# A change to a kernel

A Trainium2 kernel in raw Bass. Each change is traced through the code before it is run; then its result is given, and at the end why.

## The inputs

From the reference program:

~~~python
D_MODEL = 1024
BATCH = 1
SEQ = 256
DEPTH = 2
GRID_W = 64
D_GROUP = 256
N_GROUPS = 4
D_MIX = N_GROUPS * D_GROUP
HEAD_DIM = 64
CONV_A_WIDTH = 31
CONV_B_WIDTH = 3
SWA_Q_HEADS = D_GROUP // HEAD_DIM
SWA_KV_HEADS = 2
SWA_WINDOW = 128
SWA_BLOCK = 128
NA_HEADS = D_GROUP // HEAD_DIM
NA_KH_MAX = 8
NA_KW = 16
ROPE_THETA = 10000.0
EPS = 1e-6
NEG_INF = -1e30
SPLIT_SIZES = (
    D_GROUP, D_GROUP, D_GROUP,
    D_GROUP, D_GROUP, D_GROUP, D_GROUP,
    SWA_Q_HEADS * HEAD_DIM, SWA_KV_HEADS * HEAD_DIM,
    SWA_KV_HEADS * HEAD_DIM, D_GROUP,
    NA_HEADS * HEAD_DIM, NA_HEADS * HEAD_DIM,
    NA_HEADS * HEAD_DIM, D_GROUP,
)
D_IN = sum(SPLIT_SIZES)
D_MIX_2 = D_MODEL
FOX_WIDTH = D_MIX_2 // 4
DIL_WIDTH = D_MIX_2 // 4
HGRN_WIDTH = D_MIX_2 // 2
FOX_HEADS = FOX_WIDTH // HEAD_DIM
DIL_HEADS = DIL_WIDTH // HEAD_DIM
HGRN_EXPAND = 128
HGRN_HEADS = HGRN_WIDTH // HGRN_EXPAND
HGRN_VDIM = HGRN_WIDTH // HGRN_HEADS
HGRN_FDIM = HGRN_HEADS * HGRN_EXPAND
def setup_inputs(seed=0):
    out = dict(first_inputs(seed))
    for name, value in second_inputs(seed + 1).items():
        if name != "x":
            out[name + "_2"] = value
    return out
def setup_inputs(seed=0):
    import zlib
    import numpy as np
    out = dict(_drawn_inputs(seed))
    spreads = {}
    factors = {'conv_a_b': 4.641,
     'ln_a_g': 3.039,
     'ln_a_b': 8.0,
     'swa_sink': 8.0,
     'na_rpb': 5.955,
     'ffn1_norm_2': 4.644,
     'mix_norm_2': 4.104,
     'hgrn_lower_bounds_2': 31.968,
     'hgrn_out_norm_2': 22.678,
     'ffn2_norm_2': 5.581,
     'final_norm_2': 8.283}
    for name, (base, spread) in spreads.items():
        noise = np.random.default_rng([zlib.crc32(name.encode()), seed]).standard_normal(out[name].shape)
        drawn = base * np.exp(spread * noise) if base else spread * noise
        out[name] = jnp.asarray(drawn.astype(out[name].dtype))
    for name, factor in factors.items():
        out[name] = (out[name] * factor).astype(out[name].dtype)
    return out
~~~

## The kernel

This version passes the check below. Parts that the changes do not touch are left out, as marked.

~~~python
from contextlib import ExitStack
import numpy as np
import concourse.bass as bass
from concourse import mybir
F32 = mybir.dt.float32
F32R = mybir.dt.float32r
I32 = mybir.dt.int32
U8 = mybir.dt.uint8
ACT = mybir.ActivationFunctionType
ALU = mybir.AluOpType
X = mybir.AxisListType.X
P = 128
D = 1024
S = 256
KT = D // P
NT = S // P
DEPTH = 2
G = 256
HD = 64
NH = 4
# ... lines 21 to 23 left out
GRID_W = 64
GRID_ROWS = S // GRID_W
RPB_ROWS = 15
RPB_COLS = 31
NA_KW = 16
F = 2816
FT = F // P
RING = 3
# ... lines 32 to 37 left out
COLS_1 = {n: i * G for i, n in enumerate(
    ["a_u", "a_v", "a_z", "b_b", "b_c", "b_x", "b_z", "c_q", "c_kv", "c_z", "d_q", "d_k", "d_v", "d_z"])}
ORDER_1 = ["a_u", "a_v", "c_q", "c_kv", "d_q", "d_k", "d_v", "c_z", "d_z", "b_c", "b_x", "b_b", "b_z", "a_z"]
WOUT_1 = [2, 3, 1, 0]
FF_COL = 3 * G
COLS_2 = {"fq": 0, "fk": G, "fv": 2 * G, "dq": 3 * G + 4, "dk": 4 * G + 4, "dv": 5 * G + 4}
for _i, _n in enumerate(["hq0", "hq1", "hf0", "hf1", "hi0", "hi1", "hg0", "hg1"]):
# ... lines 45 to 50 stand in the diff
FFN = FT + FT // 2
LAYER_2 = 2 * FFN + NPROJ + NWOUT
BASE_2 = DEPTH * LAYER_1
SLOTS = BASE_2 + DEPTH * LAYER_2
FFN_TURNS = (FT // 2 - 1) // 2
# ... lines 56 to 67 left out
HORDER = [0, 2, 1, 3]
# ... lines 69 to 75 left out
NORMS = DEPTH + 3 * DEPTH
# ... lines 77 to 82 left out
A_CW, A_CB, A_LG, A_LB, A_BW, A_ROWS = 0, 62, 64, 66, 68, 74
B_HN, B_LB, B_ROWS = 0, 4, 8
# ... lines 85 to 93 left out
def constants():
# ... lines 95 to 97 left out
    for i in range(P):
# ... lines 99 to 106 left out
        elif d < 16:
# ... lines 108 to 122 left out
    for at, m in ((C_SWA, swa), (C_FOX, causal), (C_DIL, dil)):
        c[:, at:at + NT * S] = m.reshape(NT, P, S).transpose(1, 0, 2).reshape(P, NT * S)
# ... lines 125 to 142 left out
def stacks_kernel(nc, a, out):
    with ExitStack() as ctx:
# ... lines 145 to 148 left out
        def sem(name):
            return ctx.enter_context(nc.semaphore(name))
        w_raw = sb("w_raw", [P, RING, 2048])
# ... lines 152 to 166 left out
        kc = sb("kc", [P, 2, S])
# ... lines 168 to 175 left out
        rows = sb("rows", [P, 4, P])
        gT = sb("gT", [P, GAINS * KT])
        row_scale = sb("row_scale", [P, S])
        parA_all = sb("parA_all", [P, DEPTH, A_ROWS])
# ... lines 180 to 194 left out
        ffz, ffs = kc[0:FXR, 0, :], kc[0:FXR, 1, :]
# ... lines 196 to 218 left out
        padded = y_f[0:DEPTH * NH * RPB_ROWS, 0:2 * P].rearrange("n (a c) -> n a c", a=2)
        flip = rows[:, 3, :]
        pos_i = rows[:, 0:2, :].rearrange("p a b -> p (a b)").bitcast(I32)
        ROWS, TABLES, CONSTS = 16 * 2, 16 * 2, 16 * 6
        wide = psum("wide", [P, 4, 512])
        pj, mix, aux = wide[:, 0:2, :], wide[:, 2, :], wide[:, 3, :]
        big = psum("big", [P, 4, 512])
        scratch = nc.dram_tensor("rpb_rows", (DEPTH * NH * RPB_ROWS, 2, P), F32)
        shifted = nc.dram_tensor("rpb_shifted", (DEPTH * NH * RPB_ROWS, GRID_W, GRID_W), F32).ap()
# ... lines 228 to 231 left out
        pj_read = [sem("pj_read_even"), sem("pj_read_odd")]
        x_in = [sem("x_in_left"), sem("x_in_right")]
        ident_in, gain_rows_in = sem("ident_in"), sem("gain_rows_in")
        rows_in, table_in, swa_in, const_in = sem("rows_in"), sem("table_in"), sem("swa_in"), sem("const_in")
# ... lines 236 to 241 stand in the diff
        par_T = sem("par_T")
        par_ready = sem("par_ready")
        dve_chain = sem("dve_chain")
        act_chain = sem("act_chain")
        pool_chain = sem("pool_chain")
        setup_act, setup_dve = sem("setup_act"), sem("setup_dve")
        angles_ready, sines_ready = sem("angles_ready"), sem("sines_ready")
        x_block = sem("x_block")
# ... lines 250 to 300 left out
        def gain_of(n, kt):
            at = gain_row(n) * KT + kt
            return gT[:, at:at + 1]
# ... lines 304 to 307 left out
        def rows_of(w, l):
            return w.rearrange("l (k p) c -> p l k c", p=P)[:, l]
        block = ctx.enter_context(nc.Block())
        @block.sync
        def _(sp):
            def load(base, i, first, second):
                r = i % RING
                sp.wait_ge(lo_ready, base + i + 1)
                sp.sem_inc(sp_step, 1)
# ... lines 317 to 335 stand in the diff
                        :, bass.ds(l * (NH * RPB_ROWS) + (HORDER[s_] * RPB_ROWS + 7 - r), GRID_ROWS), :]
                    dst = na_bias[(r % 2) * GRID_W:(r % 2 + 1) * GRID_W, r // 2, s_, :]
                    sp.dma_start(dst.rearrange("p (a b) -> p a b", b=GRID_W), src).then_inc(bias_in, 16)
            def mixer(base, l, w_in, w_out, order, cols, wout):
                bias_at = 7 if l else 9
                for i, name in enumerate(order):
                    if base == 0 and i < 2:
                        continue
# ... lines 344 to 353 stand in the diff
                    dst = w_raw[:, (NPROJ + j) % RING, :].rearrange("p (k c) -> p k c", k=2)
                    load(base, NPROJ + j, (dst[:, 0], src[:, 2 * g]), (dst[:, 1], src[:, 2 * g + 1]))
            def ffn(base, l, wg, wu, wd):
                def gate_up(b, i, col):
                    dst = w_raw[:, i % RING, :].rearrange("p (k c) -> p k c", k=KT)
                    load(b, i, (dst[:, :, 0:P], rows_of(wg, l)[:, :, bass.ds(col, P)]),
                         (dst[:, :, P:G], rows_of(wu, l)[:, :, bass.ds(col, P)]))
                def down(b, i, tile):
                    dst = w_raw[:, i % RING, :].rearrange("p (k c) -> p k c", k=2)
                    src = wd.rearrange("l (k p) c -> p l k c", p=P)[:, l]
                    load(b, i, (dst[:, 0:1], src[:, bass.ds(tile, 1)]), (dst[:, 1:2], src[:, bass.ds(tile + 1, 1)]))
                gate_up(base, 0, 0)
                gate_up(base, 1, P)
                with sp.Fori(0, FFN_TURNS) as j:
# ... lines 368 to 375 left out
            for l in range(DEPTH):
                mixer(l * LAYER_1, l, a["w_in"], a["w_out"], ORDER_1, COLS_1, WOUT_1)
# ... lines 378 to 382 left out
            for r in range(RING - 1):
                sp.wait_ge(lo_ready, SLOTS + r + 1)
                sp.sem_inc(raw_in[r], 32)
            sp.wait_ge(out_left, 1)
            sp.dma_start(out[0, 0:P, 0:512], x[:, 0, 0:512]).then_inc(stored, 16)
            for t in range(NT):
                sp.wait_ge(out_right, t + 1)
                sp.dma_start(out[0, t * P:(t + 1) * P, 512:D], x[:, t, 512:D]).then_inc(stored, 16)
            sp.wait_ge(stored, 16 * 2 * NT)
        @block.scalar
        def _(act):
# ... lines 394 to 401 left out
            def round_hi(base, base3, i):
# ... lines 403 to 405 left out
                nc.scalar.activation(w_hi[:, r, :], w_raw[:, r, :], ACT.Copy).then_inc(hi_ready, 1)
# ... lines 407 to 423 left out
            def norm(n, base, base3):
                round_h(n, (0, 1))
                for t in range(NT):
                    act.wait_ge(x_block, n * 4 + 3 + t)
# ... lines 428 to 457 left out
            def into_ring(n, src, w):
                if n >= PROD_RING:
                    act.wait_ge(prod_used, n - PROD_RING + 1)
                nc.scalar.activation(fz[:, n % PROD_RING, :], src, ACT.Copy, scale=w).then_inc(prod_full, 1)
# ... lines 462 to 464 left out
            def second_key(l):
                act.wait_ge(aux_written, l * AUX_1 + 3)
                nc.scalar.activation(kc[:, 1, :], aux[:, 0:S], ACT.Copy).then_inc(aux_read, 1)
            def short_products(l):
                act.wait_ge(short_in, l + 1)
                for c in range(2):
                    w = [parA_all[:, l, A_BW + 2 * j + c:A_BW + 2 * j + c + 1] for j in range(TAPS_B)]
                    nc.scalar.activation(proj[:, ORDER_1.index("b_c"), c * S:(c + 1) * S], cb_in[:, c, 0:S], ACT.Copy,
# ... lines 473 to 475 left out
            def pt_copy(un, u, mx, keys=S):
                act.wait_ge(pt_written, un + u + 3)
                act.wait_ge(mix_written, mx + 1)
                dst, src = pT[:], big[:, 2:4, :].rearrange("p a b -> p (a b)")
                nc.scalar.activation(dst.rearrange("p (h k) -> p h k", k=S)[:, :, 0:keys],
                                     src.rearrange("p (h k) -> p h k", k=S)[:, :, 0:keys], ACT.Copy).then_inc(pt_read, 1)
# ... lines 482 to 485 left out
            def load_rest():
                act.wait_ge(par_T, 1)
                for dst, src in ((cst[:, C_FOX:NCONST], a["consts"][:, C_FOX:NCONST]), (pos_i, a["positions_2"][0].partition_broadcast(P)), (masks[:], a["masks"]),
                                 (flip, a["consts"][:, NCONST:NCONST + P]),
                                 (foxb_all[:], a["fox_forget_bias_2"]), (wff_all[:], a["wff"])):
                    act.dma_start(dst, src, allow_slow_non_contiguous=True).then_inc(const_in, 16)
            def half_hi(i, half):
                c = slice(half * 1024, (half + 1) * 1024)
                act.wait_ge(w_half[2 * i + half], 16)
# ... lines 495 to 501 stand in the diff
            half_hi(0, 0)
            act.wait_ge(gT_ready, 1)
            round_h(0, (0, 1))
            half_hi(1, 0)
# ... lines 506 to 508 left out
            for t in range(NT):
                act.wait_ge(x_block, 3 + t)
# ... lines 511 to 524 left out
            for l in range(DEPTH):
                base, base3, un = l * LAYER_1, l * (LAYER_1 // RING), l * 4
                gates = 0
                for i, name in enumerate(ORDER_1):
# ... lines 529 to 597 left out
            for l in range(DEPTH):
# ... lines 599 to 623 left out
                def bound_abs():
                    act.wait_ge(soft_used, l * 2 + 1)
                    for h in range(NH):
                        c = slice(h * S, (h + 1) * S)
                        ins = nc.scalar.activation(bound[:, c], fwd[:, c], ACT.Abs, bias=parB[:, B_C1 + h:B_C1 + h + 1])
                    ins.then_inc(fwd_read, 1)
                def bound_exp():
# ... lines 631 to 634 left out
                    for h in range(NH):
                        c = slice(h * S, (h + 1) * S)
# ... lines 637 to 658 left out
                def level_exp(lv):
# ... lines 660 to 662 left out
                    for side, src in ((1, fwd), (0, rev)):
                        ins = nc.scalar.activation(
                            ex.rearrange("p (n s h) -> p n s h", s=2, h=half_n)[:, :, side],
                            src.rearrange("p (n s h) -> p n s h", s=2, h=half_n)[:, :, side], ACT.Exp)
                    ins.then_inc(exp_ready, 1)
                def head_copy(t):
# ... lines 669 to 673 left out
                    act.sem_inc(aux_read, 1)
# ... lines 675 to 723 left out
            def last_squares(pos):
                t, c = LAST_ORDER[pos] % 2, slice(pos % 2 * 512, (pos % 2 + 1) * 512)
                act.wait_ge(x_block, NORMS * 4 + pos + 1)
# ... lines 727 to 740 left out
        def _(dve):
# ... lines 742 to 750 left out
            def split_lo(base, i):
                r = i % RING
                dve.wait_ge(hi_ready, base + i + 1)
                v.tensor_tensor(w_lo[:, r, :], w_raw[:, r, :], w_hi[:, r, :].bitcast(F32),
                                ALU.subtract).then_inc(lo_ready, 1)
            def split_y(src, kt, cols, ready, count):
                hi = y_hi[:, kt:kt + 2, cols] if src.shape[1] == 2 else y_hi[:, kt, cols]
                lo = y_lo[:, kt:kt + 2, cols] if src.shape[1] == 2 else y_lo[:, kt, cols]
                link(v.tensor_copy(hi, src))
                v.tensor_tensor(lo, src, hi.bitcast(F32), ALU.subtract).then_inc(ready, 1)
                dve.wait_ge(ready, count)
# ... lines 762 to 768 left out
            def add_to_x(section, b, sem_, count, factor):
                dve.wait_ge(sem_, count)
                xs = x[:, b % 2, (b // 2) * 512:(b // 2 + 1) * 512]
                v.scalar_tensor_tensor(out=xs, in0=big[:, b, :], scalar=factor, in1=xs,
                                       op0=ALU.mult, op1=ALU.add).then_inc(x_block, 1)
            def gained(t):
                v.tensor_tensor(x_gain[:, t, :], x[:, t, :], gain[:], ALU.mult).then_inc(x_gained, 1)
            def section_end(section, base, slots, factor, split):
# ... lines 777 to 783 left out
                if n == DEPTH:
                    dve.wait_ge(gain_in, 16)
                    dve.wait_ge(x_block, n * 4 + 4)
# ... lines 787 to 792 left out
            def copy_out(base, i, name, q):
                dve.wait_ge(slot_done, base + i + 4)
                if name == "c_kv":
                    v.tensor_tensor(proj[:, i, 0:S], pj[:, i % 2, 0:S], row_scale[:], ALU.mult)
                    for t in range(NT):
                        c = slice(S + t * P, S + (t + 1) * P)
# ... lines 799 to 804 left out
            def soft(un, u, bias, sink=None, keys=S):
# ... lines 806 to 815 left out
                if sink is not None:
# ... lines 817 to 820 left out
            def finish(un, u, has_sink):
# ... lines 822 to 826 left out
                dve.sem_inc(inv_ready, 1)
# ... lines 828 to 833 left out
                                sin.unsqueeze(1).to_broadcast(shape), ALU.mult).then_inc(aux_read, 1)
                link(v.tensor_tensor(out.rearrange(view, s=S), q.rearrange(view, s=S),
                                     cos.unsqueeze(1).to_broadcast(shape), ALU.mult))
                dve.wait_ge(aux_read, n + 2)
                v.tensor_tensor(out, out, tmp[:, 0:w], ALU.add).then_inc(qk_ready, 1)
# ... lines 839 to 844 stand in the diff
            for c in range(2):
                v.memset(conv_in[:, c, 0:PAD_A], 0.0)
# ... lines 847 to 855 stand in the diff
            v.tensor_tensor(gT[:, g2], gT[:, g2], gT[:, DEPTH * KT:(DEPTH + 1) * KT], ALU.mult).then_inc(gT_ready, 1)
            dve.sem_inc(aux_read, 1)
            def half_lo(i, half):
                c = slice(half * 1024, (half + 1) * 1024)
                dve.wait_ge(hi_ready if half else first_hi, i + 1)
                v.tensor_tensor(w_lo[:, i, c], w_raw[:, i, c], w_hi[:, i, c].bitcast(F32),
                                ALU.subtract).then_inc(lo_ready if half else first_lo, 1)
# ... lines 863 to 868 stand in the diff
            split_lo(0, 2)
            dve.wait_ge(par_T, 1)
            for l in range(DEPTH):
                v.tensor_copy(parA_all[:, l, :], mix[:, l * P:l * P + A_ROWS])
            link(v.tensor_copy(parB_all[:, :, 0:B_ROWS],
                               mix[:, 2 * P:2 * P + DEPTH * B_ROWS].rearrange("p (l c) -> p l c", l=DEPTH)))
# ... lines 875 to 910 left out
            for l in range(DEPTH):
# ... lines 912 to 918 left out
                def taps(j0, j1):
                    for j in range(j0, j1):
                        w = parA_all[:, l, A_CW + 2 * j:A_CW + 2 * j + 1]
                        src = conv_in[:, 0, j:j + S]
                        if j == 0:
                            link(v.tensor_scalar(conv_acc[:, 0], src, w, parA_all[:, l, A_CB:A_CB + 1], ALU.mult, ALU.add))
                        else:
                            link(v.scalar_tensor_tensor(out=conv_acc[:, 0], in0=src, scalar=w, in1=conv_acc[:, 0],
                                                        op0=ALU.mult, op1=ALU.add))
                gates = 0
                ix = {n: i for i, n in enumerate(ORDER_1)}
                two = "p (c s) -> p c s"
                def gated_y(u, kt):
                    n = step_aux()
                    g = proj[:, ix["c_z"] if u < 2 else ix["d_z"], :].rearrange(two, s=S)
                    cols = slice((u % 2) * P, (u % 2 + 1) * P)
# ... lines 935 to 937 left out
                    v.scalar_tensor_tensor(out=scaled_gate, in0=aux[:, 0:2 * P].rearrange("p (c s) -> p c s", s=P), scalar=0.5,
                                           in1=g[:, :, cols], op0=ALU.mult, op1=ALU.mult).then_inc(aux_read, 1)
                    dve.wait_ge(aux_read, n + 2)
                    dve.wait_ge(mix_written, un + u + 2)
                    v.tensor_tensor(yv, mix[:, 0:2 * P].rearrange("p (c s) -> p c s", s=P), scaled_gate, ALU.mult
                                    ).then_inc(mix_read, 1)
                    dve.wait_ge(mix_read, un + u + 2)
                    split_y(yv, kt, cols, yc_ready if u < 2 else yd_ready, l * 2 + u % 2 + 1)
                lnx = proj[:, ix["a_v"], :].rearrange("p (t c) -> p t c", t=NT)
                for i, name in enumerate(ORDER_1):
# ... lines 948 to 954 left out
                    if i == 5:
                        rotate(step_aux(), proj[:, ix["c_kv"], 0:S], cst[:, C_COS:C_COS + S],
                               cst[:, C_SIN:C_SIN + S], 1, kc[:, 0, :])
# ... lines 958 to 979 left out
                    if i in DVE_TAPS_AT:
                        done = sum(n for at, n in DVE_TAPS_AT.items() if at < i)
                        taps(done, done + DVE_TAPS_AT[i])
                        if done + DVE_TAPS_AT[i] == DVE_TAPS:
                            dve.sem_inc(conv_part, 1)
# ... lines 985 to 992 left out
                    if name in ("a_v", "c_z", "d_z", "b_z", "a_z"):
                        dve.wait_ge(tanh_ready, l * GATES_1 + gates + 1)
                        gates += 1
                        if name == "a_v":
# ... lines 997 to 1000 left out
                            dve.sem_inc(conv_src, 1)
# ... lines 1002 to 1021 left out
                split_y(y_f[:].rearrange(two, s=S), 2, slice(0, S), yb_ready, l + 1)
# ... lines 1023 to 1030 left out
                dve.sem_inc(ln_ready, 1)
# ... lines 1032 to 1085 left out
            for l in range(DEPTH):
# ... lines 1087 to 1097 left out
                def aux_in(what):
                    dve.wait_ge(aux_written, ax2 + AUX_IX_2[what] + 1)
                    dve.sem_inc(dve_step, 1)
                def aux_freed(what):
                    dve.wait_ge(aux_read, ax2 + AUX_IX_2[what] + 2)
                def plain_y(i, kt):
                    u = i - SC_2 - 2
                    aux_freed(f"out{i}")
                    cols = slice((u % 2) * P, (u % 2 + 1) * P)
# ... lines 1107 to 1158 left out
                def first_four():
# ... lines 1160 to 1167 left out
                    dve.sem_inc(ff_ready, 1)
# ... lines 1169 to 1192 left out
                    dve.sem_inc(fr_ready, 1)
# ... lines 1194 to 1208 left out
                for i, name in list(enumerate(ORDER_2))[LV_2 + 1:]:
# ... lines 1210 to 1221 left out
                    if 0 <= u < 4:
                        at = (C_FOX if u < 2 else C_DIL) + (u % 2) * S
                        n = causal_keys(u)
                        soft(un, u, cst[:, at:at + n].unsqueeze(1).to_broadcast([P, NH, n]), None, n)
# ... lines 1226 to 1242 left out
                def head_gate(t):
                    aux_in(f"hn{t}")
                    cols = slice(t * P, (t + 1) * P)
                    gate = proj[:, ix["hg0"]:ix["hg0"] + 2, :].rearrange("p a (b s) -> p (a b) s", s=S)[:, :, cols]
# ... lines 1247 to 1249 left out
                    hi, lo = y_hi[:, 4:8, cols], y_lo[:, 4:8, cols]
# ... lines 1251 to 1266 left out
            for pos, b in enumerate(LAST_ORDER):
                sem_, count = (acc_done, (NORMS - 1) * 3 + pos + 1) if pos < 3 else (slot_done, SLOTS + 3)
                add_to_x(NORMS - 1, b, sem_, count, 0.5)
                t, c = b % 2, slice(pos % 2 * 512, (pos % 2 + 1) * 512)
                dve.wait_ge(x_block, NORMS * 4 + pos + 1)
# ... lines 1272 to 1277 left out
        def _(pool):
# ... lines 1279 to 1287 left out
            def inverse_root(out_, sums, scratch_, count, n, ready):
                link(g.tensor_scalar(scratch_, sums, 1.0 / count, EPS, ALU.mult, ALU.add))
                g.tensor_tensor(out_, scratch_, minus_half[:, 0:n], ALU.pow).then_inc(ready, 1)
            def norm(k):
                for t in range(NT):
                    c = slice(t, t + 1)
                    pool.wait_ge(ss_ready, k * 2 + t + 1)
                    pool.sem_inc(pool_step, 1)
                    inverse_root(rstd[:, c], ss[:, c], ms[:, c], D, 1, rstd_ready)
# ... lines 1297 to 1324 stand in the diff
                def add_product(n, acc):
                    pool.wait_ge(prod_full, n + 1)
                    g.tensor_tensor(acc, acc, fz[:, n % PROD_RING, :], ALU.add).then_inc(prod_used, 1)
                    pool.wait_ge(prod_used, n + 1)
                part = inv_rows[:, 0, :]
                link(g.memset(part, 0.0))
                pool.wait_ge(conv_src, l + 1)
                pool.sem_inc(pool_step, 1)
                for k, (c, j) in enumerate(POOL_TAPS):
                    if k == 0:
                        link(g.tensor_scalar(conv_acc[:, c], conv_in[:, c, j:j + S], parA_all[:, l, A_CW + 2 * j + c:A_CW + 2 * j + c + 1],
                                             parA_all[:, l, A_CB + c:A_CB + c + 1], ALU.mult, ALU.add))
                        continue
                    add_product(l * PRODS + k - 1, conv_acc[:, c] if c else part)
# ... lines 1339 to 1346 stand in the diff
                for n in ("b_c", "b_x"):
                    pool.wait_ge(*evacuated(l * NPROJ + ORDER_1.index(n)))
                pool.sem_inc(pool_step, 1)
                g.tensor_tensor(cb_in[:, :, 1:1 + S], cbx, b_x.rearrange(two, s=S), ALU.mult).then_inc(short_in, 1)
# ... lines 1351 to 1354 left out
                pool.wait_ge(*evacuated(l * NPROJ + ORDER_1.index("b_b")))
                pool.sem_inc(pool_step, 1)
                g.tensor_tensor(b_c, b_c, b_b, ALU.mult).then_inc(short_conv, 1)
                pool.wait_ge(ho_ready, l + 1)
                pool.sem_inc(pool_step, 1)
# ... lines 1360 to 1362 left out
            for t in range(NT):
                c = slice(t, t + 1)
                pool.wait_ge(ss_ready, (DEPTH + 1) * 2 + t + 1)
                pool.sem_inc(pool_step, 1)
                link(g.tensor_scalar(ms_2[:, c], ss_2[:, c], 1.0 / D, ms_2[:, c], ALU.mult, ALU.add))
                g.tensor_tensor(rstd_2[:, c], ms_2[:, c], minus_half[:, 0:1], ALU.pow).then_inc(rstd_ready, 1)
            for l in range(DEPTH):
# ... lines 1370 to 1372 left out
                angle, part_of = kc[:, 0, :], kc[:, 1, :]
                link(g.tensor_copy(angle, pos_i))
                link(g.tensor_scalar(angle, angle, cst[:, C_FREQ:C_FREQ + 1], None, ALU.mult))
                for dst, quarter in ((sin2[:], 0.0), (cos2[:], 0.25)):
# ... lines 1377 to 1379 left out
                    link(g.tensor_copy(dst, angle))
                    for part in (-6.28125, -0.0019350051879882812, -3.0199159819e-07):
                        link(g.tensor_scalar(part_of, turns, part, None, ALU.mult))
                        link(g.tensor_tensor(dst, dst, part_of, ALU.add))
                    link(g.tensor_scalar(dst, dst, 2 * np.pi * quarter, None, ALU.add))
                    link(g.tensor_scalar(dst, dst, 3.1415925, -3.1415925, ALU.min, ALU.max))
                pool.sem_inc(angles_ready, 1)
# ... lines 1387 to 1394 left out
                pool.sem_inc(pool_step, 1)
# ... lines 1396 to 1405 left out
                for t in range(NT):
                    c = slice(4 * t, 4 * t + 4)
                    pool.wait_ge(ho_ready, DEPTH + l * NT + t + 1)
                    pool.sem_inc(pool_step, 1)
                    inverse_root(hrs[:, c], hss[:, c], hms[:, c], P, 4, hms_ready)
                norm(l * 3 + 5)
            for t in range(NT):
                c, n = slice(t, t + 1), (GAINS - 1) * 2 + 2 * t
                pool.wait_ge(ss_ready, n + 1)
                pool.sem_inc(pool_step, 1)
                link(g.tensor_scalar(ms[:, c], ss[:, c], 1.0 / D, EPS, ALU.mult, ALU.add))
                pool.wait_ge(ss_ready, n + 2)
                pool.sem_inc(pool_step, 1)
# ... lines 1419 to 1421 left out
        def _(pe):
            t_ = nc.tensor
            def product(o, a_hi, a_lo, b_hi, b_lo, first, last):
                t_.matmul(o, a_hi, b_hi, start=first, stop=False, skip_group_check=True)
                t_.matmul(o, a_hi, b_lo, start=False, stop=False, skip_group_check=True)
                return t_.matmul(o, a_lo, b_hi, start=False, stop=last, skip_group_check=True)
# ... lines 1428 to 1431 left out
            def project(base, i, q_free, bank, kind, between=None):
# ... lines 1433 to 1436 left out
                for half in range(2):
                    fm = kind == "FM" or (kind == "KV" and half == 0)
                    if fm:
                        o = pj[:, bank, half * S:(half + 1) * S]
                        for kt in range(KT):
                            if half * KT + kt in between:
                                between[half * KT + kt]()
                            c = slice(half * P, (half + 1) * P)
# ... lines 1445 to 1447 left out
                    for t in (range(NT) if kind == "KV" else [half]):
                        c = slice(P, G) if kind == "KV" else slice(0, G)
                        n = P if kind == "KV" else G
                        at = S + t * P if kind == "KV" else t * G
                        for kt in range(KT):
                            if kind == "TM" and half * KT + kt in between:
                                between[half * KT + kt]()
                            tt = slice(t * P, (t + 1) * P)
                            ins = product(pj[:, bank, at:at + n], h_hi[:, kt, tt], h_lo[:, kt, tt],
                                          hi[:, kt, c], lo[:, kt, c], kt == 0, kt == KT - 1)
                ins.then_inc(slot_done, 1)
            def wide_sum(o, kts, c, hi, lo, h_counts=None):
                for kt in kts:
                    if h_counts:
                        pe.wait_ge(h_ready, h_counts + kt + 1)
                    t_.matmul(o, hi[:, kt, c], h_both[:, kt].rearrange("p a s -> p (a s)"), start=kt == 0, stop=False,
                              skip_group_check=True)
                for kt in kts:
                    ins = t_.matmul(o[:, 0:S], lo[:, kt, c], h_hi[:, kt, :], start=False, stop=kt == KT - 1,
                                    skip_group_check=True)
                return ins
            def project_wide(base, i, q_free, parity):
                hi, lo = slot(i, KT)
                pe.wait_ge(lo_ready, base + i + 4)
                pe.wait_ge(*q_free)
                for half in range(2):
                    c = slice(half * P, (half + 1) * P)
# ... lines 1475 to 1481 stand in the diff
                            at = (kt % 2) * S + t * P
                            ins = t_.transpose(big[:, pair, at:at + P], x[:, t, kt * P:(kt + 1) * P], ident)
                    ins.then_inc(xT_ready, 1)
            def spread_rows(n):
                pe.wait_ge(rstd_ready, rms_count(n) * 2 + 2)
                root = rstd_2 if n == DEPTH else rstd
                for t in range(NT):
                    ins = t_.matmul(big[:, 0, t * P:(t + 1) * P], root[:, t:t + 1].to_broadcast([P, P]), ident,
                                    start=True, stop=True, skip_group_check=True)
                ins.then_inc(rb_written, 1)
            def turn_parameters():
                pe.wait_ge(rows_in, ROWS)
                for r, n in enumerate((A_ROWS, A_ROWS, DEPTH * B_ROWS)):
                    ins = t_.transpose(mix[:, r * P:r * P + n], rows[0:n, r, :], ident[0:n, 0:n])
                ins.then_inc(par_T, 1)
            def first_slots(n, base, wide_sums=False):
                def some(i, kts, fresh):
                    hi, lo = slot(i, KT)
                    for half in range(2):
                        c = slice(half * P, (half + 1) * P)
# ... lines 1502 to 1509 left out
                for i in range(2):
# ... lines 1511 to 1513 left out
                    some(i, range(4), i == 0)
# ... lines 1515 to 1519 left out
                some(0, range(4, KT), True).then_inc(slot_done, 1)
# ... lines 1521 to 1523 left out
                some(1, range(4, KT), False).then_inc(slot_done, 1)
            def tm_sum(base, i, first, last, kts, between=None, order=range(4)):
                hi, lo = slot(i, 2)
                for pos, b in enumerate(order):
# ... lines 1528 to 1530 left out
                    for kk in range(2):
                        tt = slice(t * P, (t + 1) * P)
                        c = slice(half * 512, (half + 1) * 512)
                        ins = product(big[:, b, :], y_hi[:, kts + kk, tt], y_lo[:, kts + kk, tt],
                                      hi[:, kk, c], lo[:, kk, c], first and kk == 0, last and kk == 1)
                    if last and pos < 3:
                        ins.then_inc(acc_done, 1)
                ins.then_inc(slot_done, 1)
            def scores(m, q_of, k_of, extra, keys=S):
# ... lines 1540 to 1543 left out
                for s_ in (0, 2, 1, 3):
                    h = HORDER[s_]
                    ins = t_.matmul(out_of(s_), q_of(h)[:, t * P:(t + 1) * P], k_of(h)[:, 0:keys],
                                    start=s_ % 2 == 0, stop=not extra, skip_group_check=True)
                for s_ in (0, 2, 1, 3) if extra else ():
                    ins = t_.matmul(out_of(s_), fox_l[:, HORDER[s_], t * P:(t + 1) * P], fox_r[:, 0:keys],
                                    start=False, stop=True, skip_group_check=True)
                ins.then_inc(sc_written, 1)
            def turn_probs(n, u, keys=S):
                pe.wait_ge(probs_exp, n + 1)
                pe.wait_ge(pt_read, n + 1)
                for j in range(0, 2 * NH, S // keys):
                    ins = t_.transpose(big[:, 2 + j // 4, (j % 4) * P:(j % 4 + 1) * P],
                                       probs[:, u % 2, j * P:(j + 1) * P], ident)
                ins.then_inc(pt_written, 1)
            def values(n, v_of, keys=S):
                pe.wait_ge(pt_read, n + 2)
                pe.wait_ge(mix_read, n + 1)
                for c in range(2):
                    for kt in range(keys // P):
                        for low in range(2):
                            at = (2 * HORDER[2 * c + low] + kt) * P
                            ins = t_.matmul(mix[low * HD:(low + 1) * HD, c * P:(c + 1) * P], v_of(2 * c + low, kt),
                                            pT[:, at:at + P], start=kt == 0, stop=kt == keys // P - 1, skip_group_check=True)
                ins.then_inc(mix_written, 1)
            def spread_inverse(n, u):
                pe.wait_ge(inv_ready, n + 1)
                for c in range(2):
                    for low in range(2):
                        at = 4 * (u % 2) + HORDER[2 * c + low]
                        ins = t_.matmul(aux[low * HD:(low + 1) * HD, c * P:(c + 1) * P],
                                        row_inv[:, at:at + 1].to_broadcast([P, HD]), ident, start=True, stop=True,
                                        skip_group_check=True)
                ins.then_inc(aux_written, 1)
# ... lines 1578 to 1588 stand in the diff
                n_aux = [0]
                ix = {n: i for i, n in enumerate(ORDER_1)}
                def aux_free():
                    pe.wait_ge(aux_read, l * AUX_1 + n_aux[0] + 1)
                    n_aux[0] += 1
                first_slots(l, base)
                for i, name in enumerate(ORDER_1):
                    kind = {"c_kv": "KV", "d_v": "TM"}.get(name, "FM")
                    def second_key():
                        aux_free()
                        pe.wait_ge(qk_ready, l * 2 + 2)
                        t_.matmul(aux[:, 0:S], swap, kc[:, 0, :], start=True, stop=True).then_inc(aux_written, 1)
                    if i >= 2:
                        project(base, i, evacuated(l * NPROJ + i - 2), i % 2, kind, {KT: second_key} if i == 7 else None)
                    if i in (4, 5):
                        aux_free()
                        pe.wait_ge(table_in, TABLES)
                        src = "c_q" if i == 4 else "c_kv"
                        pe.wait_ge(*evacuated(l * NPROJ + ix[src]))
                        for c in range(2 if i == 4 else 1):
                            ins = t_.matmul(aux[:, c * S:(c + 1) * S], rot1, proj[:, ix[src], c * S:(c + 1) * S],
# ... lines 1610 to 1618 left out
                    if 0 <= u < 4:
                        def half(b, h):
                            return b[(h % 2) * HD:(h % 2 + 1) * HD]
                        if u < 2:
                            pe.wait_ge(aux_read, l * AUX_1 + 4)
                            scores((l * 4 + u, u % 2),
                                   lambda h: half(proj[:, ix["c_q"], (h // 2) * S:(h // 2 + 1) * S], h),
                                   lambda h: half(kc[:, (h % 2) ^ (h // 2), :], h), False)
# ... lines 1627 to 1635 left out
                def conv_to_tm():
                    aux_free()
                    pe.wait_ge(conv_ready, l + 1)
                    for t in range(NT):
                        for c in range(2):
                            at = t * S + c * P
                            ins = t_.transpose(aux[:, at:at + P], conv_acc[:, c, t * P:(t + 1) * P], ident)
                    ins.then_inc(aux_written, 1)
                def ln_to_fm():
                    aux_free()
                    lnx = proj[:, ix["a_v"], :].rearrange("p (t c) -> p t c", t=NT)
                    for t in range(NT):
                        for c in range(2):
                            at = c * S + t * P
                            ins = t_.transpose(aux[:, at:at + P], lnx[:, t, c * P:(c + 1) * P], ident)
# ... lines 1651 to 1657 left out
            def ffn(n, base, pb):
# ... lines 1659 to 1662 left out
                def down(b, i, pbj, d, first, last):
                    pe.wait_ge(prod_ready, pbj + 2 * d + 4)
                    pe.wait_ge(lo_ready, b + i + 4)
                    tm_sum(b, i, first, last, (2 * d) % 4)
# ... lines 1667 to 1685 left out
                else:
                    tm_sum(base, FFN - 1, False, True, (FT - 2) % 4, order=LAST_ORDER)
            for l in range(DEPTH):
# ... lines 1689 to 1699 left out
                def level_tile(what, key, query, tk, tq):
                    aux_free(what)
                    for h in range(NH):
                        ins = t_.matmul(aux[:, h * P:(h + 1) * P], key[:, h * S + tk * P:h * S + (tk + 1) * P],
                                        query[:, h * S + tq * P:h * S + (tq + 1) * P], start=True, stop=True)
                    ins.then_inc(aux_written, 1)
                def packed_tile(what):
                    aux_free(what)
                    for h in range(NH):
                        c = slice(h * P, (h + 1) * P)
                        ins = t_.matmul(aux[:, c], xq[:, 0:NH * P][:, c], xq[:, NH * P:2 * NH * P][:, c], start=True, stop=True)
                    ins.then_inc(aux_written, 1)
                for i, name in enumerate(ORDER_2):
# ... lines 1713 to 1720 left out
                    def turn_second():
                        aux_free("flip")
                        pe.wait_ge(const_in, CONSTS)
                        t_.matmul(aux, flip, at_x[:].rearrange("p h t -> p (h t)"), start=True, stop=True).then_inc(aux_written, 1)
# ... lines 1725 to 1729 left out
                    elif 0 <= pl < LEVELS:
# ... lines 1731 to 1739 left out
                    if i == 1:
                        aux_free("gate")
                        pe.wait_ge(par_ready, l + 1)
                        for kt in range(KT):
                            c = slice(kt * FXR, (kt + 1) * FXR)
# ... lines 1745 to 1765 left out
                    if i in (7, 8):
                        aux_free(f"turn{i}")
                        src = ix["dq" if i == 7 else "dk"]
                        pe.wait_ge(*evacuated(mq + src))
# ... lines 1770 to 1838 left out
~~~

## The check

Each version is built for the chip and then run in the instruction-level simulator with its race detector on. The run must end, and the outputs must be finite and agree with the reference within bounds. A version can fail by a data race, a semaphore race, a deadlock, NaN or inf, wrong values, a read of memory that it has not written, or a refusal by the build. The simulator fills memory that was never written with NaN and refuses most reads of bytes that still belong to an earlier tile.

## Change 1, to the kernel above

~~~diff
--- before.py
+++ after.py
@@ -45,6 +45,9 @@
     COLS_2[_n] = 6 * G + 4 + _i * G
 ORDER_2 = ["hf0", "hf1", "hq0", "hq1", "fq", "fk", "dq", "dk", "fv", "dv", "hi0", "hi1", "hg0", "hg1"]
 WOUT_2 = [0, 1, 2, 3]
+half_k = NA_KW // 2
+PIECES = 5
+TABLE_AT = (4, 9)
 NPROJ = 14
 NWOUT = 4
 LAYER_1 = NPROJ + NWOUT
@@ -236,6 +239,7 @@
         w_half = [sem(f"w_half_{i}{half}") for i in range(2) for half in "ab"]
         first_hi, first_lo = sem("first_hi"), sem("first_lo")
         gains_T, sink_ready = sem("gains_T"), sem("sink_ready")
+        warm = sem("warm")
         rpb_a, rpb_b, rpb_s = sem("rpb_a"), sem("rpb_b"), sem("rpb_s")
         gain_in = sem("gain_in")
         bias_in = sem("bias_in")
@@ -317,19 +321,42 @@
                 for dst, src in (first, second):
                     sp.dma_start(dst, src).then_inc(raw_in[r], 16)
             def first_loads():
-                sp.dma_start(x[:, :, 0:512], a["x"][0].rearrange("(t p) d -> p t d", p=P)[:, :, 0:512]).then_inc(x_in[0], 16)
-                for half in range(2):
-                    for i in range(2):
-                        k, c = slice(half * 4, half * 4 + 4), COLS_1[ORDER_1[i]]
-                        dst = w_raw[:, i, :].rearrange("p (k c) -> p k c", k=KT)[:, k]
-                        sp.dma_start(dst, rows_of(a["w_in"], 0)[:, k, c:c + G]).then_inc(w_half[2 * i + half], 16)
+                def x_half(half):
+                    c = slice(half * 512, half * 512 + 512)
+                    sp.dma_start(x[:, :, c], a["x"][0].rearrange("(t p) d -> p t d", p=P)[:, :, c]).then_inc(x_in[half], 16)
+                def weight_half(i, half):
+                    k, c = slice(half * 4, half * 4 + 4), COLS_1[ORDER_1[i]]
+                    dst = w_raw[:, i, :].rearrange("p (k c) -> p k c", k=KT)[:, k]
+                    sp.dma_start(dst, rows_of(a["w_in"], 0)[:, k, c:c + G]).then_inc(w_half[2 * i + half], 16)
+                x_half(0)
+                weight_half(0, 0)
+                x_half(1)
+                weight_half(1, 0)
+                weight_half(0, 1)
+                weight_half(1, 1)
                 for i in range(2):
                     sp.sem_inc(raw_in[i], 32)
-                sp.dma_start(rows[0:A_ROWS, 0:DEPTH, :], a["rows_1"].rearrange("l r p -> r l p")).then_inc(rows_in, 16)
-                sp.dma_start(rows[0:DEPTH * B_ROWS, DEPTH, :], a["rows_2"]).then_inc(rows_in, 16)
             def rotations():
                 sp.dma_start(cst[:, C_ROT1:C_SWA], a["consts"][:, C_ROT1:C_SWA]).then_inc(table_in, 16)
                 sp.dma_start(sink_all[:], a["swa_sink"].rearrange("l h -> (l h)").partition_broadcast(P)).then_inc(table_in, 16)
+            def spread_table(l, piece):
+                right, last = GRID_W - half_k + 1, GRID_W - NA_KW
+                n = NH * RPB_ROWS
+                def band(row, count, first, step, rows_, cols):
+                    return bass.AP(scratch, (l * n + row) * 2 * P + first, [[2 * P, count], [step, rows_], [1, cols]])
+                dst = shifted[l * n:(l + 1) * n]
+                some = n // PIECES
+                at = piece * some
+                sp.dma_start(dst[at:at + some, half_k:right, :],
+                             band(at, some, 63 - half_k, -1, right - half_k, GRID_W)).then_inc(rpb_s, 16)
+                if piece == 0:
+                    sp.dma_start(dst[:, 0:half_k, 0:NA_KW], band(0, n, P + 63, -1, half_k, NA_KW)).then_inc(rpb_s, 16)
+                elif piece == 1:
+                    sp.dma_start(dst[:, 0:half_k, NA_KW:], band(0, n, 0, 0, half_k, last)).then_inc(rpb_s, 16)
+                elif piece == 2:
+                    sp.dma_start(dst[:, right:, last:], band(0, n, P + 63 - right + last, -1, half_k - 1, NA_KW)).then_inc(rpb_s, 16)
+                elif piece == 3:
+                    sp.dma_start(dst[:, right:, 0:last], band(0, n, 0, 0, half_k - 1, last)).then_inc(rpb_s, 16)
             def relative_bias(l, s_):
                 for r in range(GRID_ROWS):
                     src = shifted.rearrange("n c k -> c n k")[
@@ -344,10 +371,16 @@
                     src = rows_of(w_in, l)[:, :, cols[name]:cols[name] + G]
                     dst = w_raw[:, i % RING, :].rearrange("p (k c) -> p k c", k=KT)
                     load(base, i, (dst[:, 0:4], src[:, 0:4]), (dst[:, 4:8], src[:, 4:8]))
-                    if base == 0 and i == 3:
+                    if base == 0 and i == 5:
                         rotations()
+                    if order is ORDER_1 and l == 0 and TABLE_AT[0] <= i < TABLE_AT[0] + PIECES:
+                        if i == TABLE_AT[0]:
+                            sp.wait_ge(rpb_b, 16)
+                        spread_table(0, i - TABLE_AT[0])
+                    if order is ORDER_1 and l == 0 and TABLE_AT[1] <= i < TABLE_AT[1] + PIECES:
+                        spread_table(1, i - TABLE_AT[1])
                     if order is ORDER_1 and bias_at <= i < bias_at + NH:
-                        sp.wait_ge(rpb_s, (l + 1) * 16 * 5)
+                        sp.wait_ge(rpb_s, (l + 1) * 16 * (PIECES + 4))
                         relative_bias(l, i - bias_at)
                 for j, g in enumerate(wout):
                     src = rows_of(w_out, l)
@@ -495,7 +528,8 @@
                 nc.scalar.activation(w_hi[:, i, c], w_raw[:, i, c], ACT.Copy).then_inc(hi_ready if half else first_hi, 1)
             act.dma_start(cst[:, C_ID:C_ROT1], a["consts"][:, C_ID:C_ROT1]).then_inc(ident_in, 16)
             act.dma_start(rows[0:GAINS * KT, 3, :], a["gains"].rearrange("g (k p) -> (g k) p", p=P)).then_inc(gain_rows_in, 16)
-            act.dma_start(x[:, :, 512:1024], a["x"][0].rearrange("(t p) d -> p t d", p=P)[:, :, 512:1024]).then_inc(x_in[1], 16)
+            act.dma_start(rows[0:A_ROWS, 0:DEPTH, :], a["rows_1"].rearrange("l r p -> r l p")).then_inc(rows_in, 16)
+            act.dma_start(rows[0:DEPTH * B_ROWS, DEPTH, :], a["rows_2"]).then_inc(rows_in, 16)
             act.sem_inc(pt_read, 1)
             act.wait_ge(ident_in, 16)
             nc.scalar.activation(tmp[:, 0:1], ident[:, 0:1], ACT.Exp)
@@ -839,6 +873,7 @@
             dve.sem_inc(lo_ready, 3)
             dve.sem_inc(sc_read, 1)
             dve.sem_inc(mix_read, 1)
+            v.memset(kc[:, 0, :], 0.0).then_inc(warm, 1)
             dve.sem_inc(gate_done, 1)
             dve.sem_inc(prod_ready, 2)
             dve.sem_inc(xq_ready, 1)
@@ -847,9 +882,6 @@
                 v.memset(conv_in[:, c, PAD_A + S:WA], 0.0)
                 v.memset(cb_in[:, c, 0:1], 0.0)
                 v.memset(cb_in[:, c, S + 1:S + 2], 0.0)
-            for half in range(2):
-                dve.wait_ge(x_in[half], 16)
-                dve.sem_inc(x_block, 2)
             dve.wait_ge(gains_T, 1)
             link(v.tensor_copy(gT[:], aux[:, 3 * P:3 * P + GAINS * KT]))
             g2 = slice(gain_row(DEPTH) * KT, (gain_row(DEPTH) + 1) * KT)
@@ -863,6 +895,9 @@
             half_lo(0, 0)
             split_h(0, (0, 1))
             half_lo(1, 0)
+            for half in range(2):
+                dve.wait_ge(x_in[half], 16)
+                dve.sem_inc(x_block, 2)
             split_h(0, (2, 3))
             half_lo(0, 1)
             half_lo(1, 1)
@@ -1297,28 +1332,14 @@
             link(g.memset(minus_half[:], -0.5))
             link(g.tensor_scalar(ms, minus_half[:, 0:NT], -2.0, 0.0, ALU.mult, ALU.add))
             link(g.tensor_tensor(rstd, ms, minus_half[:, 0:NT], ALU.pow))
-            half = NA_KW // 2
+            half = half_k
             table = a["na_rpb"].rearrange("l h r c -> (l h r) c")
             link(g.memset(padded, NEG))
             pool.dma_start(padded[:, 0, 63 - half:63 + half], table[:, RPB_COLS // 2 - half:RPB_COLS // 2 + half]).then_inc(rpb_a, 16)
             pool.dma_start(padded[:, 1, 48:48 + RPB_COLS], table).then_inc(rpb_a, 16)
             pool.wait_ge(rpb_a, 32)
             pool.dma_start(scratch.ap(), padded).then_inc(rpb_b, 16)
-            pool.wait_ge(rpb_b, 16)
-            def spread_table(l):
-                right, last = GRID_W - half + 1, GRID_W - NA_KW
-                n, at = NH * RPB_ROWS, l * NH * RPB_ROWS * 2 * P
-                band = lambda first, step, rows_, cols: bass.AP(scratch, at + first, [[2 * P, n], [step, rows_], [1, cols]])
-                dst = shifted[l * n:(l + 1) * n]
-                for to, src in (
-                        (dst[:, half:right, :], band(63 - half, -1, right - half, GRID_W)),
-                        (dst[:, 0:half, 0:NA_KW], band(P + 63, -1, half, NA_KW)),
-                        (dst[:, 0:half, NA_KW:], band(0, 0, half, last)),
-                        (dst[:, right:, last:], band(P + 63 - right + last, -1, half - 1, NA_KW)),
-                        (dst[:, right:, 0:last], band(0, 0, half - 1, last))):
-                    pool.dma_start(to, src).then_inc(rpb_s, 16)
             norm(0)
-            spread_table(0)
             g.memset(at_in[:], 0.0)
             link(g.memset(at_x[:], 0.0))
             for l in range(DEPTH):
@@ -1339,8 +1360,6 @@
                 pool.wait_ge(conv_part, l + 1)
                 pool.sem_inc(pool_step, 1)
                 g.tensor_tensor(conv_acc[:, 0], conv_acc[:, 0], part, ALU.add).then_inc(conv_ready, 1)
-                if l < DEPTH - 1:
-                    spread_table(l + 1)
                 two = "p (c s) -> p c s"
                 b_c, b_x, b_b = (proj[:, ORDER_1.index(n), :] for n in ("b_c", "b_x", "b_b"))
                 cbx = b_c.rearrange(two, s=S)
@@ -1475,7 +1494,7 @@
                     ins = wide_sum(wide[:, 2 * parity + half, :], range(KT), c, hi, lo)
                 ins.then_inc(slot_done, 1)
             def turn_x(n, half):
-                pe.wait_ge(x_block, n * 4 + 2 * half + 2)
+                pe.wait_ge(*((x_block, n * 4 + 2 * half + 2) if n else (x_in[half], 16)))
                 for pair in (2 * half, 2 * half + 1):
                     for kt in (2 * pair, 2 * pair + 1):
                         for t in range(NT):
@@ -1578,11 +1597,17 @@
             pe.sem_inc(slot_done, 3)
             pe.sem_inc(pt_written, 2)
             pe.sem_inc(mix_written, 1)
+            def warm_up(count):
+                for _ in range(count):
+                    t_.matmul(mix[:, 0:S], kc[:, 0, 0:P], kc[:, 0, :], start=True, stop=True)
+            pe.wait_ge(warm, 1)
+            warm_up(4)
             pe.wait_ge(ident_in, 16)
             pe.wait_ge(gain_rows_in, 16)
             t_.transpose(aux[:, 3 * P:3 * P + GAINS * KT], rows[0:GAINS * KT, 3, :],
                          ident[0:GAINS * KT, 0:GAINS * KT]).then_inc(gains_T, 1)
             turn_x(0, 0)
+            warm_up(2)
             turn_x(0, 1)
             for l in range(DEPTH):
                 base, un = l * LAYER_1, l * 4
~~~

### Trace

1. The hunks, in order.
   - New constants `half_k` = 8, `PIECES` = 5, `TABLE_AT` = (4, 9).
   - New semaphore `warm`.
   - SP `first_loads`: both halves of x and four weight halves, and the `rows` loads leave. `spread_table(l, piece)` is new on SP (DRAM `scratch` to DRAM `shifted`, semaphore `rpb_s`).
   - SP `mixer`: `rotations` goes from i = 3 to i = 5, table pieces go at i = 4..8 and 9..13, and the `rpb_s` wait becomes `(l + 1) * 16 * 9`.
   - ACT: the x half load is replaced by two `rows` loads (`rows_in`).
   - DVE: memset of `kc[:, 0, :]` with `warm`; the `x_block` increments move later.
   - Pool: loses `wait_ge(rpb_b, 16)` and both table spreads.
   - PE: `turn_x` waits on `x_in` for n = 0; `warm_up` writes `mix[:, 0:S]`.

2. Constants. `half_k` is placed after `NA_KW = 16`, so it is 8. Pool's `half = half_k` is the same number as before. n = 4 * 15 = 60 and `some` = 60 // 5 = 12, so the five pieces cover rows 0..59 exactly.

3. Bounds of `band`. For the piece body, first = 63 - 8 = 55, step -1 and 57 - 8 = 49 rows, so the lowest start is 55 - 48 = 7 and the highest element is 55 + 63 = 118, inside 256. Piece 0's edge starts at 191 and falls to 184, plus 15 columns. Piece 2's starts at 128 + 63 - 57 + 48 = 182, with 7 rows. All lie inside one 2 * P row. The destinations are those of the old five copies, the first cut into five; they are disjoint and cover the same cells.

4. Early loads. Does `turn_x(0, half)` read x before it lands? `x_in[half]` gets one increment of 16 from one SP DMA, and PE waits for 16. The Trainium skill (DMA: Bandwidth & Descriptors) says the full 16 means all data has landed. DVE waits on the same two semaphores before giving `x_block` 2 + 2, so ACT's `x_block` wait for 3 still needs both halves. Closed.

5. Can the moved `x_block` increments make a cycle? DVE reaches them after `half_lo(1, 0)`, which waits `first_hi` 2. ACT gives that in `half_hi(1, 0)`, printed before its `x_block` wait. The earlier `round_h(0, (0, 1))` needs the PE transposes, which no longer need DVE's `x_block`. No cycle appears in the printed lines.

6. `rows` on ACT. Two DMAs give 32 in total and PE waits `ROWS` = 32, which is the whole sum. Rows 0..2 and row 3 are different regions. `load_rest` overwrites them only after `par_T`, which PE raises after its transposes. Closed.

7. Warm-up. The DVE memset writes `kc[:, 0, :]` and its own completion raises `warm`; PE waits 1, so the 128 by 256 moving operand and the 128-column stationary operand are written. The output is 256 fp32 columns of the `mix` bank, within 2 KiB, with `start=True`. The parameter transposes overwrite `mix` later on the same engine, and the skill's PSUM page says matmuls start and complete in program order. DVE reads `mix` only after `par_T`. DVE rewrites `kc` in `rotate` only after later PE output. Closed.

8. Removed pool wait. `padded` is a view of `y_f`, read by the scratch DMA. Who orders later writers of `y_f`? SP waits `rpb_b` at i = 4 before loading slot 5, so anything needing slot 5 or later follows it. The printed `split_y(y_f...)` is after the projection loop. Earlier writers, if any, stand in lines left out. `scratch` is read by SP only after the same wait.

9. `rotations` at i = 5. PE waits `table_in` after project 4. Load 5 needs `lo_ready` 6; with the initial 3 that is the split of slots 0, 1, 2, none of which waits on PE's i = 4 work. SP's `rpb_b` wait depends on pool DMAs issued before `norm(0)`. No deadlock.

10. `rpb_s` counts. Table 0: pieces 0..3 issue two DMAs each and piece 4 one, giving 9 DMAs and 144. Table 1 gives another 144. For l = 1 the wait is 288, the sum of all, so every DMA must have finished. Closed for l = 1.

11. For l = 0, `bias_at` = 9. Which increments can meet the wait of 144? Trip by trip: i = 4, 5, 6, 7 issue 32 each (128) and i = 8 issues 16 (144). At i = 9 the line `if ... TABLE_AT[1] <= i` comes before the bias line and runs `spread_table(1, 0)`: two more DMAs, 32 more on `rpb_s`. Only then does SP run `sp.wait_ge(rpb_s, 144)`. Up to 176 is possible at that wait, so seven table-0 DMAs plus the two of table 1 meet it, or partial counts of several.

12. Does anything order table 0's completions before table 1's first piece? Between i = 8 and that issue SP only waits `lo_ready` in `load(base, 9, ...)`, which concerns weights. The only other wait, `rpb_b`, was at i = 4. Could one issuing queue be enough? The DMA page states that completion is not FIFO per issuing engine, and warns that in-flight DMAs sharing one semaphore can let a wait pass early. The shapes even differ: 12 rows against 60 give different engine counts. Not closed.

13. Consequence: `relative_bias(0, 0)` at once reads `shifted` rows of table 0, possibly before the last table-0 pieces land. At i = 10..12 still more table-1 increments precede each wait, so 144 never again names table 0 alone. In the old code table 1 was issued by pool after `conv_part`, not by SP ahead of its own wait.

14. Weighing. Early loads, warm-up, `rows` and index bounds hold. The certain finding is the structure at i = 9: a wait of 144 reachable by different sets of increments. A DRAM read race on `shifted` follows from that same wait. The ambiguous wait comes first, so a semaphore race is forecast.

Verdict before the run: it fails with a semaphore race (chance of passing: 17 in 100).

### Result

The version failed with a semaphore race.

~~~text
SemaphoreRace: SP (I-107) waits for semaphore $127 rpb_s >= 144, which can be met by SP (I-73) (incremented it to 16), SP (I-74) (incremented it to 32), SP (I-81) (incremented it to 48), SP (I-82) (incremented it to 64), SP (I-87) (incremented it to 80), SP (I-88) (incremented it to 96), SP (I-93) (incremented it to 112), SP (I-94) (incremented it to 128), SP (I-99) (incremented it to 144) and also by SP (I-81) (incremented it to 48), SP (I-82) (incremented it to 64), SP (I-87) (incremented it to 80), SP (I-88) (incremented it to 96), SP (I-93) (incremented it to 112), SP (I-94) (incremented it to 128), SP (I-99) (incremented it to 144), SP (I-104) (incremented it to 160), SP (I-105) (incremented it to 176): on hardware the wait may pass after either.
~~~

## Trying a fix

Step 11 names the fault and step 12 leaves it open: I-104 and I-105 are the two DMAs of `spread_table(1, 0)`, and they can replace I-73 and I-74 of table 0 in the wait I-107 for 144. Each table needs its own count.

~~~diff
--- before.py
+++ after.py
@@ -241,5 +241,6 @@
         gains_T, sink_ready = sem("gains_T"), sem("sink_ready")
         warm = sem("warm")
-        rpb_a, rpb_b, rpb_s = sem("rpb_a"), sem("rpb_b"), sem("rpb_s")
+        rpb_a, rpb_b = sem("rpb_a"), sem("rpb_b")
+        rpb_s = [sem(f"rpb_s_{l}") for l in range(DEPTH)]
         gain_in = sem("gain_in")
         bias_in = sem("bias_in")
@@ -349,13 +350,13 @@
                 at = piece * some
                 sp.dma_start(dst[at:at + some, half_k:right, :],
-                             band(at, some, 63 - half_k, -1, right - half_k, GRID_W)).then_inc(rpb_s, 16)
+                             band(at, some, 63 - half_k, -1, right - half_k, GRID_W)).then_inc(rpb_s[l], 16)
                 if piece == 0:
-                    sp.dma_start(dst[:, 0:half_k, 0:NA_KW], band(0, n, P + 63, -1, half_k, NA_KW)).then_inc(rpb_s, 16)
+                    sp.dma_start(dst[:, 0:half_k, 0:NA_KW], band(0, n, P + 63, -1, half_k, NA_KW)).then_inc(rpb_s[l], 16)
                 elif piece == 1:
-                    sp.dma_start(dst[:, 0:half_k, NA_KW:], band(0, n, 0, 0, half_k, last)).then_inc(rpb_s, 16)
+                    sp.dma_start(dst[:, 0:half_k, NA_KW:], band(0, n, 0, 0, half_k, last)).then_inc(rpb_s[l], 16)
                 elif piece == 2:
-                    sp.dma_start(dst[:, right:, last:], band(0, n, P + 63 - right + last, -1, half_k - 1, NA_KW)).then_inc(rpb_s, 16)
+                    sp.dma_start(dst[:, right:, last:], band(0, n, P + 63 - right + last, -1, half_k - 1, NA_KW)).then_inc(rpb_s[l], 16)
                 elif piece == 3:
-                    sp.dma_start(dst[:, right:, 0:last], band(0, n, 0, 0, half_k - 1, last)).then_inc(rpb_s, 16)
+                    sp.dma_start(dst[:, right:, 0:last], band(0, n, 0, 0, half_k - 1, last)).then_inc(rpb_s[l], 16)
             def relative_bias(l, s_):
                 for r in range(GRID_ROWS):
@@ -381,5 +382,5 @@
                         spread_table(1, i - TABLE_AT[1])
                     if order is ORDER_1 and bias_at <= i < bias_at + NH:
-                        sp.wait_ge(rpb_s, (l + 1) * 16 * (PIECES + 4))
+                        sp.wait_ge(rpb_s[l], 16 * (PIECES + 4))
                         relative_bias(l, i - bias_at)
                 for j, g in enumerate(wout):
~~~

Each table's semaphore receives exactly nine increments of 16, so a wait for 144 names all nine DMAs of that table, whatever SP issues for the other. One more semaphore is needed; the message's index 127 suggests room below 256. The remaining risk is a second race that the first report hid, such as a writer of `y_f` in left-out lines that Pool's removed wait used to hold back. Chance of passing: 85 in 100.

The patched version passed the check.

The pass confirms that nine DMAs per layer meet each wait and that no second fault in the simulator lay behind the first; `y_f`, which the forecast left to left-out lines, drew no report. The patch cures the fault and keeps the change and its overlap between the tables, for one more semaphore. Moving table 1's pieces behind the layer-0 waits would also serve, but would give up that overlap. The patched version was not run on a chip.

## Why change 1 failed

The rule: a wait for a total shows that a batch has landed only if no increment from outside the batch can stand in for one of its own. An increment that the wait does not count, and that could stand in for a counted one, has to be ordered after the wait or after the counted increments. Neither holds at I-107: SP issues I-104 and I-105 before that wait, and issue order on SP does not put their completions after those of table 0.

Before the change Pool issued table 1 after its wait for `conv_part`; that this also placed it after the layer-0 waits is likely, and rests on left-out lines.

On hardware the result could be wrong: `relative_bias(0, 0)` could read `shifted` cells not yet written. That outcome was not run.

The trace in hindsight. The forecast of the trace was right, and steps 11 and 12 decided it.
Step 8 left earlier writers of `y_f` to lines left out, and step 5 ruled out a cycle in the printed lines only. The pass of the patched version shows no race or deadlock there in the simulator. The DRAM read race of step 13 follows from the same wait and is not named by the message; in the patched version the wait for `rpb_s[0]` needs every DMA of table 0, which closes it too.

To carry over. When DMAs of two batches increment one semaphore, check at each wait for the first batch whether the second has already been issued; if it has, and nothing made the second batch's increments come after those of the first, the first batch's total no longer shows that the first batch landed.
